# A change to a kernel

A Trainium2 kernel in raw Bass. Each change is traced through the code before it is run; then its result is given, and at the end why.

## The inputs

From the reference program:

~~~python
D_MODEL = 1024
BATCH = 1
SEQ = 256
DEPTH = 2
N_META = 16
D_CONV = 512
CONV_A_WIDTH = 3
DN_HEADS = 4
DN_HEAD_DIM = 128
DN_DIM = DN_HEADS * DN_HEAD_DIM
DN_CONV_WIDTH = 4
DN_CHUNK = 64
D_MIX = D_CONV + DN_DIM
IN_DIM = 3 * D_CONV + 4 * DN_DIM + 2 * DN_HEADS
SWA_HEADS = 16
SWA_KV_HEADS = 4
SWA_HEAD_DIM = 64
SWA_WINDOW = 128
SWA_BLOCK = 128
D_FF = 2816
FFN_CONV_WIDTH = 3
EPS = 1e-6
N_EVEN = (DEPTH + 1) // 2
N_ODD = DEPTH // 2
N_HEADS = 16
HEAD_DIM = D_MODEL // N_HEADS
D_FF_2 = 4 * D_MODEL
N_MIXERS = 2
N_A_LAYERS = (DEPTH + 1) // 2
N_B_LAYERS = DEPTH // 2
NUM_BUCKETS = 32
MAX_DISTANCE = 128
MOBA_BLOCK = 256
MOBA_TOPK = 3
MOBA_Q_CHUNK = 64
DSA_Q_LORA = 256
DSA_KV_LORA = 256
IDX_HEADS = 8
IDX_DIM = 64
DSA_TOPK_MAX = 256
DSA_Q_CHUNK = 128
DSA_IN_DIM = DSA_Q_LORA + DSA_KV_LORA + IDX_DIM + IDX_HEADS
NEG = -1e30
_drawn_inputs = setup_inputs
def setup_inputs(seed=0):
    out = dict(first_inputs(seed))
    for name, value in second_inputs(seed + 1).items():
        if name != "x":
            out[name + "_2"] = value
    return out
def setup_inputs(seed=0):
    import zlib
    import numpy as np
    out = dict(_drawn_inputs(seed))
    spreads = {}
    factors = {'swa_q_norm_w': 5.555,
     'swa_k_norm_w': 5.458,
     'swa_sinks': 8.0,
     'dsa_g_q_2': 3.002,
     'dsa_g_kv_2': 4.969}
    for name, (base, spread) in spreads.items():
        noise = np.random.default_rng([zlib.crc32(name.encode()), seed]).standard_normal(out[name].shape)
        drawn = base * np.exp(spread * noise) if base else spread * noise
        out[name] = __import__('jax').numpy.asarray(drawn.astype(out[name].dtype))
    for name, factor in factors.items():
        out[name] = (out[name] * factor).astype(out[name].dtype)
    return out
~~~

## The kernel

This version passes the check below. Parts that the changes do not touch are left out, as marked.

~~~python
from contextlib import ExitStack
import numpy as np
import concourse.bass as bass
from concourse import mybir
F32 = mybir.dt.float32
F32R = mybir.dt.float32r
ALU = mybir.AluOpType
ACT = mybir.ActivationFunctionType
AX_X = mybir.AxisListType.X
P = 128
D = 1024
KD = D // P
# ... lines 13 to 27 left out
LINEARS = (
    ("mix_in", 29, KD, 1, 1), ("mix_out", 8, KD, 1, 1),
    ("up0", 2 * GATES, KD, 1, 1), ("down0", 8, GATES, 2, 1),
    ("swa_in", 12, KD, 1, 1), ("swa_out", 8, KD, 1, 1),
    ("up1", 2 * GATES, KD, 1, 1), ("down1", 8, GATES, 2, 1),
    ("moba_in", 24, KD, 1, 1), ("moba_out", 8, KD, 1, 1),
    ("mlp_up0", DFF2 // P, KD, 1, 1), ("mlp_down0", 8, DFF2 // P, 4, 1),
    ("dsa_in", 5, KD, 1, 1), ("dsa_q", 12, 2, 1, 4), ("dsa_k", 8, 2, 1, 4), ("dsa_v", 2, KD, 1, 1),
    ("dsa_out", 8, KD, 1, 1),
    ("mlp_up1", DFF2 // P, KD, 1, 1), ("mlp_down1", 8, DFF2 // P, 4, 1),
)
RING = 4
# ... lines 40 to 59 left out
class Linear:
    def __init__(self, name, tiles, chunks, per_tile, per_piece, piece0, tile0):
        self.name, self.tiles, self.chunks = name, tiles, chunks
        self.per_tile, self.per_piece = per_tile, per_piece
        self.piece0, self.tile0 = piece0, tile0
# ... lines 65 to 76 left out
def build(nc, x_t, weights, params_d, consts_d, rel_scratch, out_t):
    ctx = ExitStack()
    with ctx:
# ... lines 80 to 102 left out
        h = sb("h", [P, KD, T])
        x_hi = sb("x_hi", [P, KD, T], F32R)
        x_lo = sb("x_lo", [P, KD, T], F32R)
        y_hi = sb("y_hi", [P, KD, T], F32R)
        y_lo = sb("y_lo", [P, KD, T], F32R)
# ... lines 108 to 149 left out
        evac_done = S("evac_done")
# ... lines 151 to 156 left out
        part_loaded = [S(f"part_loaded{i}") for i in range(KD // 2)]
# ... lines 158 to 197 left out
        fin = sb_alias("fin", [P, KD, SEQ], y_hi)
# ... lines 199 to 201 left out
        def act_round(act, g, i=0, step=RING):
            if g >= END_PIECE:
                return
            slot, turn = at_piece(g, i, step)
            act.wait_ge(landed[slot], 16 * (g // RING + 1) + i * (16 * step // RING))
            if g >= RING:
                act.wait_ge(piece_used, g - RING + 1 + i * step)
            nc.scalar.activation(w_hi[:, slot, 0:WIDTHS[g]], raw[:, slot, 0:WIDTHS[g]],
                                 ACT.Copy).then_inc(hi_ready, 1)
        def dve_rest(dve, g, i=0, step=RING):
            if g >= END_PIECE:
                return
            slot, _ = at_piece(g, i, step)
            dve.wait_ge(hi_ready, g + 1 + i * step)
            nc.vector.tensor_tensor(w_lo[:, slot, 0:WIDTHS[g]], raw[:, slot, 0:WIDTHS[g]],
                                    w_hi[:, slot, 0:WIDTHS[g]].bitcast(F32),
                                    ALU.subtract).then_inc(lo_ready, 1)
        def wait_tile(eng, lin, t, i=0, step=0):
# ... lines 220 to 225 left out
        def tile_bank(lin, t):
            if lin is LIN["mix_in"] and t >= Q0:
                return bank[t % 2]
            if lin in (LIN["swa_in"], LIN["moba_in"]):
                return bank[(lin.tile0 + t) % 2]
            if lin.tile0 > LIN["swa_in"].tile0:
                return bank[(3, 1, 0, 2)[(lin.tile0 + t) % BANKS]]
            return bank[(lin.tile0 + t) % BANKS]
        def pe_tile(pe, lin, t, i=0, step=0, ready=None, part=None):
            a, n = cols(lin.name, t)
            out = tile_bank(lin, t)[:, 0:n]
            part = part or (0, lin.chunks)
            if part[0] == 0 and lin.tile0 + t >= BANKS:
                two = lin in (LIN["swa_in"], LIN["moba_in"]) or (lin is LIN["mix_in"] and t >= Q0)
                behind = 2 if two else BANKS
                pe.wait_ge(evac_done, lin.tile0 + t - behind + 1 + i * step)
            for q in range(lin.per_tile):
                g = lin.piece0 + t // lin.per_piece * lin.per_tile + q
                slot = g % RING
                pe.wait_ge(lo_ready, g + 1 + i * (step * lin.per_tile // lin.per_piece))
                k = lin.chunks // lin.per_tile
                for c in range(max(0, part[0] - q * k), min(k, part[1] - q * k)):
                    w0 = (t % lin.per_piece * k + c) * P
                    whi, wlo = w_hi[:, slot, w0:w0 + P], w_lo[:, slot, w0:w0 + P]
                    chunk = q * k + c
                    if ready is not None:
                        ready(chunk)
                    xh, xl = inputs(lin.name, chunk, t)
                    end = chunk == lin.chunks - 1
                    nc.tensor.matmul(out, whi, xh, start=(chunk == 0), stop=False)
                    nc.tensor.matmul(out, whi, xl, start=False, stop=False)
                    mm = nc.tensor.matmul(out, wlo, xh, start=False, stop=end)
                if t % lin.per_piece == lin.per_piece - 1 and part[0] < (q + 1) * k <= part[1]:
                    mm.then_inc(piece_used, 1)
                elif lin.per_piece > 1 and t % lin.per_piece < lin.per_piece - 1:
                    mm.then_inc(S("part_done"), 1)
# ... lines 262 to 267 left out
        def pe_linear(pe, name, tiles=None):
# ... lines 269 to 281 left out
            for t in range(begun):
                pe_tile(pe, lin, t, ready=ready if t == 0 else None, part=(chunk, KD))
            for t in range(begun, min(4, tiles)):
                pe_tile(pe, lin, t, ready=ready if t == 0 else None)
# ... lines 286 to 288 left out
            if lin.per_piece == 1 and rounds > 0:
                with pe.Fori(0, rounds) as i:
                    for t in range(4):
                        pe_tile(pe, lin, 4 + t, i, 4)
# ... lines 293 to 295 left out
            for t in rest:
                pe_tile(pe, lin, t)
# ... lines 298 to 344 left out
        def dve_resid(dve, name):
# ... lines 346 to 348 left out
            for t in range(lin.tiles):
                short = lin.per_tile == 1
                if not short:
                    for q in range(lin.per_tile):
                        dve_rest(dve, lin.piece0 + t * lin.per_tile + q + AHEAD)
# ... lines 354 to 356 left out
                if short and t < lin.tiles - 1:
                    dve_rest(dve, lin.piece0 + t + AHEAD)
# ... lines 359 to 362 left out
            if lin.per_tile == 1:
                dve_rest(dve, lin.piece0 + lin.tiles - 1 + AHEAD)
        def act_resid(act, name):
            lin = LIN[name]
            for t in range(lin.tiles):
                if lin.per_tile > 1 or t == 0:
                    for q in range(lin.per_tile):
                        act_round(act, lin.piece0 + t * lin.per_tile + q + AHEAD)
                act.wait_ge(evac_done, lin.tile0 + t + 1)
                if RESID[name] != "final":
                    act_x_hi(act, RESID[name], t)
                else:
                    if t == KD - 1:
# ... lines 376 to 378 left out
                if lin.per_tile == 1 and t < lin.tiles - 1:
                    act_round(act, lin.piece0 + t + 1 + AHEAD)
        def pool_resid(pool, name):
            lin = LIN[name]
            for t in range(lin.tiles - (RESID[name] == "final")):
                pool.wait_ge(evac_done, lin.tile0 + t + 1)
# ... lines 385 to 398 left out
        def dve_gated(dve, name):
# ... lines 400 to 403 left out
            def product(j, i):
                dve.wait_ge(S("silu_done"), p0 + j + 1 + 2 * i)
                dve.wait_ge(evac_done, lin.tile0 + 2 * j + 2 + 4 * i)
                nc.vector.tensor_tensor(av[:, j % 2, c0:], sg[:, j % 2, c0:], vr[:, j % 2, c0:],
                                        ALU.mult).then_inc(a_ready, 1)
            def low(j, i):
                dve.wait_ge(a_hi_ready, a0 + j + 1 + 2 * i)
                nc.vector.tensor_tensor(a_lo[:, j + 2 * i, c0:], av[:, j % 2, c0:],
                                        a_hi[:, j + 2 * i, c0:].bitcast(F32),
                                        ALU.subtract).then_inc(a_lo_ready, 1)
            def slot_a(j, i):
                dve_rest(dve, lin.piece0 + 2 * j + AHEAD, i, 4)
# ... lines 416 to 423 left out
            def slot_b(j, i):
                g = gb[:, j % 2, :]
                dve_rest(dve, lin.piece0 + 2 * j + 1 + AHEAD, i, 4)
# ... lines 427 to 437 left out
                if j:
                    low(j - 1, i)
            gated_slots(dve, name, slot_a, slot_b)
            product(GATES - 1, 0)
            low(GATES - 1, 0)
        def act_gated(act, name):
# ... lines 444 to 447 left out
            def high(j, i):
                act.wait_ge(a_ready, p0 + j + 1 + 2 * i)
                nc.scalar.activation(a_hi[:, j + 2 * i, c0:], av[:, j % 2, c0:],
                                     ACT.Copy).then_inc(a_hi_ready, 1)
            def slot_a(j, i):
                act_round(act, lin.piece0 + 2 * j + AHEAD, i, 4)
# ... lines 454 to 457 left out
            def slot_b(j, i):
                act_round(act, lin.piece0 + 2 * j + 1 + AHEAD, i, 4)
                act.wait_ge(evac_done, lin.tile0 + 2 * j + 1 + 4 * i)
                nc.scalar.activation(cb[:, j % 2, c0:], gb[:, j % 2, IN_UP + c0:], ACT.Copy,
                                     scale=conv_w(name, 2, j + 2 * i)).then_inc(S("tap_done"), 1)
                if j:
                    high(j - 1, i)
# ... lines 465 to 470 left out
            high(GATES - 1, 0)
# ... lines 472 to 536 left out
        def dve_mix(dve, name):
            lin = LIN[name]
            def rest(t):
                dve_rest(dve, lin.piece0 + t + AHEAD)
# ... lines 541 to 575 left out
            def gate_out(j):
                t = GLU0 + 3 * j + 2
                evict(t, sg[:, 0, :])
                dve.wait_ge(evac_done, lin.tile0 + t + 1)
# ... lines 580 to 692 left out
            dve.wait_ge(evac_done, lin.tile0 + BA + 1)
# ... lines 694 to 811 left out
        def act_mix(act, name):
            lin = LIN[name]
            def round_(t):
                act_round(act, lin.piece0 + t + AHEAD)
            def tap3(u):
                act.wait_ge(evac_done, lin.tile0 + CONV_TILES[u] + 1)
# ... lines 818 to 900 left out
            act.wait_ge(evac_done, lin.tile0 + BA + 1)
# ... lines 902 to 941 left out
            for k in range(4):
                act.wait_ge(evac_done, lin.tile0 + Z_TILES[k] + 1)
# ... lines 944 to 1012 left out
        def pool_mix(pool, name):
# ... lines 1014 to 1024 left out
            def glu(j):
                pool.wait_ge(evac_done, LIN[name].tile0 + GLU0 + 3 * j + 2)
# ... lines 1027 to 1076 left out
        def pe_mix(pe, name):
# ... lines 1078 to 1219 left out
            def tile(t):
                pe_tile(pe, lin, t, ready=ready if t == 0 else None)
            def part(t, a, b):
                pe_tile(pe, lin, t, part=(a, b))
# ... lines 1224 to 1239 left out
            pe.wait_ge(evac_done, lin.tile0 + 9)
# ... lines 1241 to 1348 left out
            pe.wait_ge(evac_done, lin.tile0 + GLU0 + 11)
            pe_tile(pe, out, 0, ready=early, part=(0, MIX_EARLY))
            pe_tile(pe, out, 1, part=(0, MIX_EARLY))
            pe.wait_ge(S("osq_ready"), 3)
            pe_tile(pe, out, 2, part=(0, MIX_EARLY))
# ... lines 1354 to 1500 left out
        SWA0 = LIN["swa_in"].tile0
        def swa_square(t):
            return sqr[:, (t + 2) % 3, :]
        def dve_swa(dve, name):
# ... lines 1505 to 1512 left out
            dve_rest(dve, lin.piece0 + AHEAD)
# ... lines 1514 to 1517 left out
            for t in range(1, 4):
                dve_rest(dve, lin.piece0 + t + AHEAD)
                tile(t)
            dve_rest(dve, lin.piece0 + 4 + AHEAD)
# ... lines 1522 to 1566 left out
            for p in range(SWA_STEPS):
                if p < HEADS // 2:
# ... lines 1569 to 1572 left out
                    if p < 6:
                        dve_rest(dve, lin.piece0 + (6 if p else 5) + p + AHEAD)
# ... lines 1575 to 1578 left out
                    if p == 0:
                        dve_rest(dve, lin.piece0 + 6 + AHEAD)
# ... lines 1581 to 1588 left out
        def act_swa(act, name):
# ... lines 1590 to 1594 left out
            act_round(act, lin.piece0 + AHEAD)
            act_std(act, name)
            for t in range(1, 4):
                act_round(act, lin.piece0 + t + AHEAD)
# ... lines 1599 to 1603 left out
            act_round(act, lin.piece0 + 4 + AHEAD)
# ... lines 1605 to 1612 left out
            act_round(act, lin.piece0 + 5 + AHEAD)
# ... lines 1614 to 1629 left out
            for p in range(SWA_STEPS):
# ... lines 1631 to 1637 left out
                if p < HEADS // 2:
                    if 0 < p < 6:
                        act_round(act, lin.piece0 + 6 + p + AHEAD)
# ... lines 1641 to 1643 left out
                    if p == 0:
                        act_round(act, lin.piece0 + 6 + AHEAD)
# ... lines 1646 to 1726 left out
        def pe_swa(pe, name):
# ... lines 1728 to 1778 left out
            pe_tile(pe, lin, 4)
            pe_tile(pe, lin, 5)
# ... lines 1781 to 1804 left out
            for p in range(SWA_STEPS):
# ... lines 1806 to 1815 left out
                if p < 6:
                    pe_tile(pe, lin, 6 + p)
                if p == 6:
                    pe.wait_ge(evac_done, SWA0 + 11)
                    pe_tile(pe, out, 0, ready=early, part=(0, 4))
                if p == 7:
                    pe.wait_ge(evac_done, SWA0 + 12)
                    pe_tile(pe, out, 1, part=(0, 4))
                if p == 8:
                    swa.wait(pe, "max", 2 * HEADS)
                    pe_tile(pe, out, 2, part=(0, 4))
# ... lines 1827 to 1835 left out
            pe_tile(pe, out, 0, ready=early, part=(4, SWA_EARLY))
            pe_tile(pe, out, 1, part=(4, SWA_EARLY))
            pe_tile(pe, out, 2, part=(4, SWA_EARLY))
# ... lines 1839 to 1854 left out
        def dve_moba(dve, name):
# ... lines 1856 to 1866 left out
            def rest(t):
                dve_rest(dve, lin.piece0 + t + AHEAD)
# ... lines 1869 to 1889 left out
        def act_moba(act, name):
            lin = LIN[name]
            def round_(t):
                act_round(act, lin.piece0 + t + AHEAD)
# ... lines 1894 to 1914 left out
        def pe_moba(pe, name):
            lin = LIN[name]
            out = LIN["moba_out"]
            def value_turn(p):
                pe.wait_ge(evac_done, lin.tile0 + 3 * p + 3)
# ... lines 1920 to 1928 left out
            for p in range(HEADS // 2):
                t = 3 * p + 3
                pe.wait_ge(evac_done, lin.tile0 + 3 * p + 2)
                pair_scores(pe, moba, p)
                value_turn(p)
                if t < lin.tiles:
                    pe_tile(pe, lin, t)
                    pe_tile(pe, lin, t + 1)
                    pair_turn(pe, moba, p)
                    pe_tile(pe, lin, t + 2)
                    pe.wait_ge(S("mv_ready"), p + 1)
                    pair_values(pe, moba, p)
                else:
                    pe_tile(pe, out, 0, ready=early, part=(0, MOBA_EARLY))
                    moba.wait(pe, "max", 2 * HEADS)
                    pe_tile(pe, out, 1, part=(0, MOBA_EARLY))
                    pair_turn(pe, moba, p)
                    pe_tile(pe, out, 2, part=(0, 4))
                    pe.wait_ge(S("mv_ready"), p + 1)
                    pair_values(pe, moba, p)
                    pe_tile(pe, out, 2, part=(4, MOBA_EARLY))
# ... lines 1950 to 1955 left out
        def dve_mlp(dve, name):
            lin = LIN[name]
            def low(t, i):
                dve.wait_ge(a_hi_ready, ACT0[name] + t + 1 + 4 * i)
                nc.vector.tensor_tensor(m_lo[:, t + 4 * i, :], av[:, t % 2, 0:SEQ],
                                        m_hi[:, t + 4 * i, :].bitcast(F32),
                                        ALU.subtract).then_inc(a_lo_ready, 1)
            def slot(t, i):
                dve_rest(dve, lin.piece0 + t + AHEAD, i, 4)
                if t == 0:
                    dve_rstd(dve, name)
                wait_tile(dve, lin, t, i, 4)
                nc.vector.scalar_tensor_tensor(out=vr[:, t % 2, 0:SEQ], in0=tile_bank(lin, t)[:, 0:SEQ],
                                               scalar=0.0, in1=rstd[:, 0:SEQ], op0=ALU.max,
                                               op1=ALU.mult).then_inc(evac_done, 1)
                if t:
                    low(t - 1, i)
            mlp_rounds(dve, lin, slot)
            low(lin.tiles - 1, 0)
        def act_mlp(act, name):
            lin = LIN[name]
            def slot(t, i):
                act_round(act, lin.piece0 + t + AHEAD, i, 4)
                if t == 0:
                    act_std(act, name)
                else:
                    squares(t - 1, i)
            def squares(t, i):
                act.wait_ge(evac_done, lin.tile0 + t + 1 + 4 * i)
                nc.scalar.activation(av[:, t % 2, 0:SEQ], vr[:, t % 2, 0:SEQ],
                                     ACT.Square).then_inc(S("mlp_sq"), 1)
                nc.scalar.activation(m_hi[:, t + 4 * i, :], vr[:, t % 2, 0:SEQ],
                                     ACT.Square).then_inc(a_hi_ready, 1)
            mlp_rounds(act, lin, slot)
            squares(lin.tiles - 1, 0)
        (ds_, qq, kk, vrow_d, bias_d, sm_d, pt_d, st_d) = U([
            ("ds_", [P, 6, SEQ]), ("qq", [P, 12, SEQ]), ("kk", [P, 8, SEQ]), ("vrow_d", [P, 2, D]),
            ("bias_d", [P, HEADS, 2 * P]), ("sm_d", [P, 6, 3 * P]), ("pt_d", [P, 2, 2, 3 * P]),
            ("st_d", [P, HEADS, 8])], u_at)
        sm_at = u_at + 26 * SEQ + 2 * D + HEADS * 2 * P
        sqd, _ = place(sm_at + 18 * P, "sqd", [P, 4, SEQ])
        rl, _ = place(sm_at, "rl", [P, 4, 3 * P])
        score = sb_alias("score", [P, 3 * P], vr)
        pick = place(where[av.name], "pick", [P, 3 * P], F32R)[0]
        ident_r = place(where[sg.name], "ident_r", [P, P], F32R)[0]
        head_w = small[:, 8:24]
        top8 = small[:, 24:40]
        c_std, c_rec = small[:, 40:44], small[:, 44:48]
        DSA_EARLY = 5
        dsa = Pairs(
            "dsa", "dsa_out", 2 * P, P, 0, 0,
            lambda p, r, g: qq[r, p, P * g:P * (g + 1)],
            lambda p, r, g: kk[r, p, 0:P * (g + 1)],
            lambda p, j, chunk: vrow_d[:, chunk, (2 * p + j) * HD:(2 * p + j + 1) * HD],
            lambda u: bias_d[:, u, :], lambda u: bias_d[:, u, P:2 * P], lambda u, x: -1.0,
            (sm_d, pt_d, st_d), 6, ((bank[0], bank[1]), (bank[2], bank[3])), (bank[6], bank[7]), True)
        def dve_dsa(dve, name):
            lin, q, k, v = LIN[name], LIN["dsa_q"], LIN["dsa_k"], LIN["dsa_v"]
            def reciprocals(g):
                dve.wait_ge(S("c_std_ready"), g + 1)
                nc.vector.reciprocal(c_rec[:, 2 * g:2 * g + 2],
                                     c_std[:, 2 * g:2 * g + 2]).then_inc(S("c_rec_ready"), 1)
            def normed(g):
                dve.wait_ge(S("c_spread"), g + 1)
                for f in (2 * g, 2 * g + 1):
                    nc.vector.scalar_tensor_tensor(
                        out=ds_[:, f, :], in0=ds_[:, f, :], scalar=prm_col("g_kv" if g else "g_q", f % 2),
                        in1=bank[5 - g][:, 0:SEQ], op0=ALU.mult, op1=ALU.mult).then_inc(S("c_ready"), 1)
            def low(g):
                for f in (2 * g, 2 * g + 1):
                    dve.wait_ge(y_hi_ready, Y0["dsa_q"] + f + 1)
                    nc.vector.tensor_tensor(y_lo[:, f, META:T], ds_[:, f, :],
                                            y_hi[:, f, META:T].bitcast(F32),
                                            ALU.subtract).then_inc(y_lo_ready, 1)
            nc.vector.tensor_copy(ident_r[:], ident).then_inc(S("ident_ready"), 1)
            for t in range(5):
                dve_rest(dve, lin.piece0 + t + AHEAD)
                if t == 0:
                    dve_rstd(dve, name)
                if t == 3:
                    reciprocals(0)
                if t == 4:
                    low(0)
                wait_tile(dve, lin, t)
                nc.vector.tensor_tensor(ds_[:, t, :], tile_bank(lin, t)[:, 0:SEQ], rstd[:, 0:SEQ],
                                        ALU.mult).then_inc(evac_done, 1)
                if t == 3:
# ... lines 2043 to 2049 stand in the diff
                if t == 1:
                    dve.wait_ge(S("keys_spread"), 1)
                    nc.vector.tensor_copy(ds_[HD:P, 5, :], bank[7][HD:P, 0:SEQ]).then_inc(S("keys_both"), 1)
            dve.wait_ge(S("w_turned"), 1)
# ... lines 2054 to 2061 stand in the diff
                dve.wait_ge(S("relu_done"), hd + 1)
                for x, (c0, w, w0) in enumerate(groups):
                    prev = (C("causal")[:, 2 * P - w:2 * P] if hd == 0 else score[:, c0:c0 + w])
                    if hd:
                        dve.wait_ge(S("score_done"), 2 * hd - 1 + x)
                    nc.vector.scalar_tensor_tensor(
# ... lines 2068 to 2077 stand in the diff
                    else:
                        dve.wait_ge(S("taken"), 2 * r - 1 + x)
                    nc.vector.max(top8[:, 8 * x:8 * x + 8], score[:, c0:c0 + w]).then_inc(S("top8"), 1)
                for x, (c0, w, _) in enumerate(groups):
                    dve.wait_ge(S("top8"), 2 * r + 1 + x)
                    nc.vector.match_replace(score[:, c0:c0 + w], top8[:, 8 * x:8 * x + 8],
                                            score[:, c0:c0 + w], GONE).then_inc(S("taken"), 1)
            dve.wait_ge(S("taken"), TOPK // 4)
            nc.vector.tensor_scalar(pick[:], score[:], 0.5 * GONE, NEG, ALU.is_gt,
                                    ALU.mult).then_inc(S("pick_ready"), 1)
            for part in range(4):
                dve.wait_ge(part_loaded[part], 32)
            for p in range(HEADS // 2 + 3):
                if p < HEADS // 2:
                    pair_reduce(dve, dsa, p)
                if 1 <= p <= HEADS // 2:
                    pair_norm(dve, dsa, p - 1)
                if p in (2, 3, 4):
                    dve_rest(dve, v.piece0 + p)
                if p > 2:
                    pair_low(dve, dsa, p - 3)
        def act_dsa(act, name):
            lin, q, k, v = LIN[name], LIN["dsa_q"], LIN["dsa_k"], LIN["dsa_v"]
            def deviations(g):
                act.wait_ge(S("c_sum"), g + 1)
                nc.scalar.activation(c_std[:, 2 * g:2 * g + 2], bank[6][:, 384 + 2 * g:386 + 2 * g], ACT.Sqrt,
                                     bias=eps[:, 0:1], scale=1.0 / (2 * P)).then_inc(S("c_std_ready"), 1)
            def high(g):
                for f in (2 * g, 2 * g + 1):
                    act.wait_ge(S("c_ready"), f + 1)
                    nc.scalar.activation(y_hi[:, f, META:T], ds_[:, f, :], ACT.Copy).then_inc(y_hi_ready, 1)
            def keep(lin, t, dst, scale=1.0):
                wait_tile(act, lin, t)
                nc.scalar.activation(dst, tile_bank(lin, t)[:, 0:SEQ], ACT.Copy,
                                     scale=scale).then_inc(evac_done, 1)
            def queries(*tiles):
                for t in tiles:
                    keep(q, t, qq[:, t - 4, :], HD ** -0.5)
            def relus(*heads):
                for hd in heads:
                    act.wait_ge(S("idx_done"), hd + 1)
                    if hd >= 4:
                        act.wait_ge(S("score_done"), 2 * hd - 6)
                    nc.scalar.activation(rl[:, hd % 4, :], bank[5 + hd % 3][:, 0:3 * P],
                                         ACT.Relu).then_inc(S("relu_done"), 1)
            for t in range(5):
                act_round(act, lin.piece0 + t + AHEAD)
                if t == 0:
                    act_std(act, name)
                if t == 3:
                    deviations(0)
                if t == 4:
                    high(0)
            deviations(1)
# ... lines 2132 to 2142 stand in the diff
            relus(4, 5)
            queries(7)
            relus(6, 7)
            queries(8, 9)
            act_round(act, v.piece0)
            queries(10, 11)
            act_round(act, v.piece0 + 1)
            for t in range(8):
                keep(k, t, kk[:, t, :])
                if t % 4 == 3:
                    act_round(act, v.piece0 + 2 + t // 4)
            act_round(act, v.piece0 + 4)
            nc.scalar.activation(small[:, 4:5], eps[:, 0:1], ACT.Exp)
            act.wait_ge(piece_used, v.piece0 + 2)
            for b in range(4):
                ins = nc.scalar.activation(vrow_d[:, b // 2, 512 * (b % 2):512 * (b % 2 + 1)], bank[4 + b][:],
                                           ACT.Copy)
                if b % 2:
                    ins.then_inc(evac_done, 1)
            for p in range(HEADS // 2 + 2):
                if p < HEADS // 2:
                    pair_exps(act, dsa, p)
                if 1 <= p <= HEADS // 2:
                    pair_copies(act, dsa, p - 1)
                if p > 1:
                    pair_high(act, dsa, p - 2)
        def pool_dsa(pool, name):
            lin = LIN[name]
            for f in range(4):
                pool.wait_ge(evac_done, lin.tile0 + f + 1)
                nc.gpsimd.tensor_tensor(sqd[:, f, :], ds_[:, f, :], ds_[:, f, :],
                                        ALU.mult).then_inc(S("sqd_ready"), 1)
        def pe_dsa(pe, name):
            lin, q, k, v = LIN[name], LIN["dsa_q"], LIN["dsa_k"], LIN["dsa_v"]
            def sums(g):
                pe.wait_ge(S("sqd_ready"), 2 * g + 2)
                for tok in range(2):
                    at = 384 + 2 * g + tok
                    for f in range(2):
                        mm = nc.tensor.matmul(bank[6][:, at:at + 1], sqd[:, 2 * g + f, P * tok:P * (tok + 1)],
                                              C("ones")[:, 0:1], start=(f == 0), stop=(f == 1))
                mm.then_inc(S("c_sum"), 1)
            def spread(g):
                pe.wait_ge(S("c_rec_ready"), g + 1)
                for tok in range(2):
                    at = 2 * g + tok
                    mm = nc.tensor.matmul(bank[5 - g][:, P * tok:P * (tok + 1)], c_rec[:, at:at + 1].to_broadcast([P, P]), ident,
                                          start=True, stop=True)
                mm.then_inc(S("c_spread"), 1)
            def index_scores(*heads):
                for hd in heads[::2]:
                    for c0, w, g in ((0, 2 * P, 1), (2 * P, P, 0)):
                        for j in range(2):
                            if hd + j >= 3 and g:
                                pe.wait_ge(S("relu_done"), hd + j - 2)
                            r = slice(HD * j, HD * j + HD)
                            mm = nc.tensor.matmul(bank[5 + (hd + j) % 3][:, c0:c0 + w],
                                                  qq[r, 8 + hd // 2, P * g:P * (g + 1)], ds_[r, 4 + j, 0:w],
                                                  start=True, stop=True)
# ... lines 2202 to 2211 stand in the diff
                pe.wait_ge(y_lo_ready, Y0["dsa_q"] + c + 1)
            for t in range(2):
                pe_tile(pe, q, t)
            pe.wait_ge(evac_done, lin.tile0 + 5)
            nc.tensor.matmul(bank[7][HD:P, 0:SEQ], ident[0:HD, 0:HD], ds_[0:HD, 4, :], start=True,
                             stop=True).then_inc(S("keys_spread"), 1)
            for t in range(2, 4):
                pe_tile(pe, q, t)
            pe.wait_ge(S("c_ready"), 2)
            for g in range(2):
                tr = nc.tensor.transpose(bank[4][:, 384 + 8 * g:384 + 8 * (g + 1)],
                                         ds_[HD:HD + 8, 4, P * g:P * (g + 1)], ident[HD:HD + 8, HD:HD + 8])
            tr.then_inc(S("w_turned"), 1)
            spread(1)
            pe_tile(pe, q, 4)
            pe.wait_ge(evac_done, q.tile0 + 4)
            pe.wait_ge(S("keys_both"), 1)
            for t in range(5, 9):
                index_scores(2 * t - 10, 2 * t - 9)
                pe_tile(pe, q, t)
            for t in range(9, 12):
                pe_tile(pe, q, t)
            pe_linear(pe, "dsa_k")
            pe.wait_ge(S("relu_done"), 8)
            pe.wait_ge(S("w_ready"), 1)
            pe.wait_ge(S("c_ready"), 4)
            for c in range(2):
                g = v.piece0 + c
                slot = g % RING
                pe.wait_ge(lo_ready, g + 1)
                for b in range(4):
                    tok, cs = META + P * (b // 2), slice(512 * (b % 2), 512 * (b % 2 + 1))
                    xh, xl = y_hi[:, 2 + c, tok:tok + P], y_lo[:, 2 + c, tok:tok + P]
                    nc.tensor.matmul(bank[4 + b][:], xh, w_hi[:, slot, cs], start=(c == 0), stop=False)
                    nc.tensor.matmul(bank[4 + b][:], xl, w_hi[:, slot, cs], start=False, stop=False)
                    mm = nc.tensor.matmul(bank[4 + b][:], xh, w_lo[:, slot, cs], start=False, stop=(c == 1))
                mm.then_inc(piece_used, 1)
            out = LIN["dsa_out"]
            def early(c):
                pe.wait_ge(y_lo_ready, Y0["dsa_out"] + c + 1)
            def masks(p):
                pe.wait_ge(S("pick_ready"), 1)
                for j in range(2):
                    nc.tensor.matmul(dsa.score_bank(2 * p + j)[:, 0:2 * P], ident_r[:], pick[:, 0:2 * P],
                                     start=False, stop=False, skip_group_check=True)
                    nc.tensor.matmul(dsa.score_bank(2 * p + j)[:, 2 * P:3 * P], ident_r[:], pick[:, 2 * P:3 * P],
                                     start=False, stop=True, skip_group_check=True).then_inc(dsa.s["scores"], 1)
            pe.wait_ge(S("ident_ready"), 1)
            pe.wait_ge(evac_done, k.tile0 + 8)
            for p in range(2):
                pair_scores(pe, dsa, p)
            for p in range(2):
                masks(p)
            pe.wait_ge(evac_done, v.tile0 + 2)
            for p in range(HEADS // 2):
                if p + 2 < HEADS // 2:
                    pair_scores(pe, dsa, p + 2)
                    masks(p + 2)
                pair_turn(pe, dsa, p)
                if p:
                    pair_values(pe, dsa, p - 1)
                if p == 6:
                    pe_tile(pe, out, 0, ready=early, part=(0, DSA_EARLY))
                if p == 7:
                    dsa.wait(pe, "max", 2 * HEADS)
                    pe_tile(pe, out, 1, part=(0, DSA_EARLY))
            pair_values(pe, dsa, HEADS // 2 - 1)
            pe_tile(pe, out, 2, part=(0, DSA_EARLY))
        def act_final(act):
            act.wait_ge(ms_done, NORMS["final"] + 1)
            nc.scalar.activation(f_std, bank[4][:, 0:2], ACT.Sqrt, bias=eps[:, 0:1],
                                 scale=1.0 / D).then_inc(std_done, 1)
        def dve_final(dve):
            dve.wait_ge(std_done, NORMS["final"] + 1)
            nc.vector.reciprocal(f_rec, f_std).then_inc(rstd_done, 1)
            dve.wait_ge(S("fin_scaled"), KD)
            dve.wait_ge(S("f_spread"), 1)
            for c, n in F_GROUPS:
                nc.vector.tensor_tensor(fin[:, c:c + n, :], fin[:, c:c + n, :],
                                        bank[6][:, 0:SEQ].unsqueeze(1).to_broadcast([P, n, SEQ]),
# ... lines 2292 to 2328 left out
        def _(sp):
# ... lines 2330 to 2335 left out
            for name in ORDER:
                lin = LIN[name]
                g = lin.piece0
                if lin is LIN["mix_in"]:
                    load(lin, g)
                    for c in range(0, KD, 2):
# ... lines 2342 to 2372 left out
        def _(act):
            act.dma_start(prm[:], params_d).then_inc(S("prm_loaded"), 16)
            act_round(act, 0)
            act.wait_ge(S("prm_loaded"), 16)
            for c in range(KD):
                act.wait_ge(part_loaded[c // 2], 16)
                act_x_hi(act, "mix_in", c)
            for g in range(1, AHEAD):
                act_round(act, g)
            for c in range(KD):
# ... lines 2383 to 2387 left out
        def _(dve):
# ... lines 2389 to 2391 left out
            dve_rest(dve, 0)
            dve.wait_ge(S("prm_loaded"), 16)
            for c in range(KD):
                dve.wait_ge(part_loaded[c // 2], 16)
                dve_x_lo(dve, "mix_in", c)
            for g in range(1, AHEAD):
                dve_rest(dve, g)
            dve.wait_ge(S("x_squared"), KD)
# ... lines 2400 to 2460 left out
    lin = LIN[name]
# ... lines 2462 to 2472 left out
def lay_out(a):
# ... lines 2474 to 2480 left out
    part = lambda m, k: m[:, k * P:(k + 1) * P]
# ... lines 2482 to 2497 left out
    qkv_w = a["moba_w_qkv_2"][0].reshape(D, 3, KD, P).transpose(0, 2, 1, 3)
# ... lines 2499 to 2532 left out
    x_t = np.ascontiguousarray(h0.T).reshape(KD, P, T)
    return x_t, weights, prm
def kernel(**inputs):
# ... lines 2536 to 2544 left out
    out = nc.dram_tensor("out", (KD, P, SEQ), F32, kind="ExternalOutput").ap()
# ... lines 2546 to 2548 left out
~~~

## The check

Each version is built for the chip and then run in the instruction-level simulator with its race detector on. The run must end, and the outputs must be finite and agree with the reference within bounds. A version can fail by a data race, a semaphore race, a deadlock, NaN or inf, wrong values, a read of memory that it has not written, or a refusal by the build. The simulator fills memory that was never written with NaN and refuses most reads of bytes that still belong to an earlier tile.

## Change 1, to the kernel above

~~~diff
--- before.py
+++ after.py
@@ -2043,7 +2043,6 @@
                     dve.wait_ge(evac_done, lin.tile0 + 2)
                     normed(0)
             reciprocals(1)
-            dve_rest(dve, k.piece0)
             for t in range(4):
                 wait_tile(dve, q, t)
                 nc.vector.tensor_copy(qq[:, 8 + t, :], tile_bank(q, t)[:, 0:SEQ]).then_inc(evac_done, 1)
@@ -2054,8 +2053,9 @@
             dve.wait_ge(S("c_spread"), 2)
             nc.vector.tensor_copy(head_w, bank[4][:, 384:400]).then_inc(S("w_ready"), 1)
             normed(1)
+            low(1)
+            dve_rest(dve, k.piece0)
             dve_rest(dve, k.piece0 + 1)
-            low(1)
             dve.wait_ge(S("w_ready"), 1)
             groups = ((0, 2 * P, 8), (2 * P, P, 0))
             for hd in range(8):
@@ -2068,10 +2068,9 @@
                         out=score[:, c0:c0 + w], in0=rl[:, hd % 4, c0:c0 + w],
                         scalar=head_w[:, w0 + hd:w0 + hd + 1], in1=prev, op0=ALU.mult,
                         op1=ALU.add).then_inc(S("score_done"), 1)
-            dve_rest(dve, v.piece0)
             for r in range(TOPK // 8):
-                if r == 0:
-                    dve_rest(dve, v.piece0 + 1)
+                if r in (1, 3):
+                    dve_rest(dve, v.piece0 + r // 2)
                 for x, (c0, w, _) in enumerate(groups):
                     if r == 0:
                         dve.wait_ge(S("score_done"), 15 + x)
@@ -2132,11 +2131,10 @@
             for part in range(4):
                 load_bias(act, bias_d, part * HEADS // 4, HEADS // 4, part_loaded[part])
             act_round(act, k.piece0)
+            queries(4)
+            high(1)
+            relus(0, 1)
             act_round(act, k.piece0 + 1)
-            act.wait_ge(evac_done, q.tile0 + 4)
-            queries(4)
-            relus(0, 1)
-            high(1)
             queries(5)
             relus(2, 3)
             queries(6)
@@ -2202,10 +2200,11 @@
                             if g == 0:
                                 mm.then_inc(S("idx_done"), 1)
             pe_linear(pe, name, 3)
+            pe_tile(pe, lin, 3, part=(0, 2))
             sums(0)
-            pe_tile(pe, lin, 3, part=(0, 5))
+            pe_tile(pe, lin, 3, part=(2, 6))
             spread(0)
-            pe_tile(pe, lin, 3, part=(5, KD))
+            pe_tile(pe, lin, 3, part=(6, KD))
             pe_tile(pe, lin, 4)
             sums(1)
             for c in range(2):
~~~

### Trace

1. Hunks in order.
   - DVE `dve_rest(dve, k.piece0)` leaves its place before the q copies (w_lo, lo_ready).
   - It returns after `normed(1)` and `low(1)`; `low(1)` now precedes both k rests (y_lo, y_lo_ready).
   - The v rests go to r = 1 and r = 3 of the top-k loop.
   - ACT: `queries(4)`, `high(1)` and `relus(0, 1)` precede `act_round(act, k.piece0 + 1)`. The line `act.wait_ge(evac_done, q.tile0 + 4)` is gone.
   - PE: tile 3 of dsa_in is split 0-2, 2-6, 6-8, with `sums(0)` after the first part (bank[6]).

2. Piece numbers. Let L be dsa_in's piece0: dsa_in holds L..L+4, q L+5..L+7, k L+8 and L+9, v L+10 and L+11. DVE's later `v.piece0 + p`, p = 2, 3, 4, gives L+12..L+14, so AHEAD is 3 and the five-tile loop ends at L+7. The new DVE order is L+8, L+9, L+10 (r=1), L+11 (r=3). ACT rounds in the same order. Ascending counts of hi_ready and lo_ready are kept.

3. Does the delayed L+8 starve PE? It is first needed by `pe_linear(pe, "dsa_k")`, after all q tiles. DVE reaches it after `low(1)`, which waits for y_hi_ready from `high(1)`. ACT issues `high(1)` after `queries(4)`, so PE must finish q tile 4. That needs L+6, already split at t = 3, and `spread(1)`, whose `reciprocals(1)` stands before the DVE copies. `high(1)` itself needs `normed(1)`, which precedes `low(1)`. No cycle.

4. L+9: `act_round` needs piece L+5 used (q tiles 0-3), with `relus(0, 1)` ahead of it. Those relus wait only for idx_done 1 and 2, from PE `index_scores(0, 1)`. These need keys_both and the q copies, not k weights. DVE then waits for L+9 before its score loop; ACT's relus 0-3 need no score_done. No cycle.

5. v rests: L+10 at r = 1 needs ACT past `queries(8, 9)`, L+11 at r = 3 past `queries(10, 11)`. By then relus(6, 7) wait for score_done up to 8, and DVE has finished all sixteen scores. PE reads v pieces after its own lo_ready waits. y_lo of chunks 2 and 3 comes from `low(1)`, earlier on DVE than lo_ready L+11; both v chunks sit behind later DVE increments. Closed.

6. PE split: `part=(0, 2)`, `(2, 6)`, `(6, KD)` cover 0..7. `start` falls at chunk 0, `stop` at 7, and piece_used increments only when `part[0] < 8 <= part[1]`, the last part. bank[6] is outside the four tile banks, so the opened group keeps its bits. `sums(0)` waits for sqd_ready 2, from dsa_in tiles 0 and 1, already produced. Fine.

7. The removed wait. evac_done is one counter: DVE adds for q tiles 0..3 (`qq[:, 8 + t, :]`), ACT for tile 4 (`keep`). With E = q.tile0, DVE should carry it E to E+4 and ACT to E+5. Question: does anything still put ACT's increment after DVE's tile 3?
   - ACT before `queries(4)`: `act_round(act, k.piece0)` needs its own piece landed and piece L+4 used, `deviations(1)` only c_sum 2.
   - `keep` calls `wait_tile`, whose body is left out; its use is to wait for PE's tile.
   - PE before tile 4: c_ready 2, the transposes, `spread(1)` with c_rec_ready 2, then the bank wait E+4-BANKS+1. The four-entry bank tuple indexed modulo BANKS gives BANKS 4, so the wait is E+1: only tile 0's copy.
   - `high(1)` would order it: c_ready 3 and 4 come from `normed(1)`, after all four copies on DVE. It stands after `queries(4)`.

   So no printed line orders them.

8. Consequence. PE runs `pe.wait_ge(evac_done, q.tile0 + 4)` after tile 4. With DVE at three copies (E+3) and ACT adding one, the count is E+4 and the wait passes without tile 3's copy. The lower `pe_tile` bank waits for tiles 5 to 7 (E+2, E+3, E+4) are met by the same mixed increments. Tile 7 reuses tile 3's bank, and index heads 6 and 7 read qq[11], which that copy writes. Separate engines synchronise only through semaphores, as the Trainium skill's architecture overview states, so DVE's usual lead proves nothing.

9. The instruction sequences imply no deadlock, and the new operands are legal. The outstanding fault is the evac_done counter, fed by two unordered engines while PE waits for it to reach `q.tile0 + 4`. Data races through qq[11] or tile 3's bank are downstream of it. Values would probably be right under usual timing, so the detector's report on the semaphore is the expected first failure. The one reservation is the unprinted `wait_tile`.

Verdict before the run: it fails with a semaphore race (chance of passing: 7 in 100).

### Result

The version failed with a semaphore race.

~~~text
SemaphoreRace: Activation (I-2491) increments semaphore 107:evac_done from 242 to 243 and is not ordered after PE (I-11769)'s wait for it >= 242, which can be met by DVE (I-4794) (incremented it to 240), DVE (I-4798) (incremented it to 241), DVE (I-4800) (incremented it to 242) and also by DVE (I-4794) (incremented it to 240), DVE (I-4798) (incremented it to 241) and this update: on hardware the wait may pass after either.
~~~

## Trying a fix

Step 7 found it: Activation's 242 to 243 is `keep` for q tile 4, DVE's 240 to 242 are q copies 1 to 3, and PE's 242 is `q.tile0 + 4`. Deleting ACT's wait was the fault; it must return before `queries(4)`.

~~~diff
--- before.py
+++ after.py
@@ -2132,4 +2132,5 @@
                 load_bias(act, bias_d, part * HEADS // 4, HEADS // 4, part_loaded[part])
             act_round(act, k.piece0)
+            act.wait_ge(evac_done, q.tile0 + 4)
             queries(4)
             high(1)
~~~

The count of `q.tile0 + 4` can then come only from DVE's four copies, and ACT adds after it. No cycle arises: those copies need `deviations(1)`, which stands before the wait, and q weights already split. `high(1)`, the later k rests and the v rests keep their new places with ascending counts. The remaining risk is an ordering in left-out lines that the first fault hid; it looks small. Chance of passing: 90 in 100.

The patched version passed the check.

The run confirms that the restored wait closes the reported race; the patched version was not run on a chip, and the moved hunks were not tested alone. It cures the fault, because Activation's increment again follows DVE's fourth copy. It gives up only the deletion of that wait. The cause's "it must return" is too strong: by step 7, `high(1)` ahead of `queries(4)` would order the two as well.

## Why change 1 failed

The rule comes from the message: a wait must not be reachable by alternative sets of unordered increments. Before the change, ACT's own wait for DVE's four copies kept the sets apart.

A chip is exposed at PE's wait too: the message says that on hardware it may pass after either. By the printed lines the data stay ordered all the same: until `index_scores(2, 3)` waits for a relu that follows `high(1)`, PE needs only DVE's copies of q tiles 0 and 1, which even the mixed count contains.

The trace in hindsight. Step 7 decided it, by listing what PE knows before tile 4 and finding nothing that puts DVE's fourth copy before ACT's increment; step 8 supplied the two ways of meeting E+4. Summing LINEARS, with 22 gate tiles and DFF2 of 4096 from the inputs, gives E = 238, and so the message's count.

Step 8 is false in its data consequence, and step 9 repeats it. `index_scores(2, 3)` waits for relu_done 1, `relus(0, 1)` follow `high(1)` on ACT, and `high(1)` waits for c_ready 3 and 4, which `normed(1)` raises after all four copies. That puts the reads of qq[11] and tile 7's use of tile 3's bank after DVE's fourth copy. Step 7 had noted that `high(1)` orders the copies, but step 8 did not follow that order on to the relus.

Step 7 set aside the left-out `wait_tile` body; the message confirms that it does not order ACT after DVE's last copy. BANKS 4 was inferred, and agrees with the message. The patched version's pass agrees with steps 3 to 6 that the other hunks hold. Step 9's "Values would probably be right" was a guess that no run settled.

To carry over. When a wait is removed ahead of an engine's increment of a counter that another engine also increments, look at every wait on that counter that the increment could help to meet without being meant to. The increment must still be ordered after that wait, or after the increments that the wait is meant to count.
